# A change to a kernel

A Trainium2 kernel in raw Bass. Each change is traced through the code before it is run; then its result is given, and at the end why.

## The inputs

From the reference program:

~~~python
D_MODEL = 1024
BATCH = 1
SEQ = 256
DEPTH = 1
N_MIXERS = 2
MLSTM_HEADS = 4
MLSTM_DK = 128
MLSTM_DV = D_MODEL // MLSTM_HEADS
MLSTM_CHUNK = 128
QK_WIDTH = MLSTM_HEADS * MLSTM_DK
V_WIDTH = MLSTM_HEADS * MLSTM_DV
N_GATE_COLS = 4 * MLSTM_HEADS
MLSTM_IN_WIDTH = 2 * QK_WIDTH + 2 * V_WIDTH + N_GATE_COLS
FORGET_BIAS = 3.0
POOL_WINDOWS = (2, 4, 8, 16)
POOL_GROUPS = len(POOL_WINDOWS)
POOL_GROUP_WIDTH = D_MODEL // POOL_GROUPS
D_FF = 4 * D_MODEL
PLE_DIM = 256
N_MLSTM_LAYERS = (DEPTH + N_MIXERS - 1) // N_MIXERS
N_POOL_LAYERS = DEPTH // N_MIXERS
EPS = 1e-6
CHUNK = 64
Q_BLOCK = 128
FOX_HEADS = 8
FOX_HEAD_DIM = 64
FOX_WIDTH = FOX_HEADS * FOX_HEAD_DIM
RWKV_HEADS = 8
RWKV_HEAD_DIM = 64
RWKV_WIDTH = RWKV_HEADS * RWKV_HEAD_DIM
W_LORA = 64
A_LORA = 64
G_LORA = 128
GN_EPS = 64e-5
PEER_HEADS = 8
PEER_N_KEYS = 128
PEER_N_EXPERTS = PEER_N_KEYS * PEER_N_KEYS
PEER_HALF = 128
PEER_TOPK = 16
PEER_TOKEN_BLOCK = 128
DN_ALPHA = (2 * DEPTH) ** 0.25
LN_EPS = 1e-5
def setup_inputs(seed=0):
    out = dict(first_inputs(seed))
    for name, value in second_inputs(seed + 1).items():
        if name != "x":
            out[name + "_2"] = value
    return out
def setup_inputs(seed=0):
    import zlib
    import numpy as np
    out = dict(_drawn_inputs(seed))
    spreads = {}
    factors = {'norm_ple': 5.877,
     'ple_gate_b': 26.945,
     'fox_f_bias_2': 38.144,
     'rwkv_w2_2': 8.0,
     'rwkv_k_k_2': 37.732,
     'rwkv_k_a_2': 3.901,
     'rwkv_ln_g_2': 4.872,
     'rwkv_ln_b_2': 33.527,
     'ln1_b_2': 3.963,
     'ln2_b_2': 5.682}
    for name, (base, spread) in spreads.items():
        noise = np.random.default_rng([zlib.crc32(name.encode()), seed]).standard_normal(out[name].shape)
        drawn = base * np.exp(spread * noise) if base else spread * noise
        out[name] = __import__('jax').numpy.asarray(drawn.astype(out[name].dtype))
    for name, factor in factors.items():
        out[name] = (out[name] * factor).astype(out[name].dtype)
    return out
~~~

## The kernel

This version passes the check below. Parts that the changes do not touch are left out, as marked.

~~~python
from contextlib import ExitStack
import concourse.bass as bass
from concourse import mybir
ALU = mybir.AluOpType
ACT = mybir.ActivationFunctionType
F32 = mybir.dt.float32
F32R = mybir.dt.float32r
BF16 = mybir.dt.bfloat16
U32 = mybir.dt.uint32
AX_X = mybir.AxisListType.X
P = 128
S = 256
NT = S // P
D = 1024
# ... lines 15 to 29 left out
PH, NK, TOPK = 8, 128, 16
LISTS = 2 * PH
SETS = ((96, 32),)
TS = sum(n for _, n in SETS)
TD = S - TS
STEPS = TS
PICKS = sum(P // n for _, n in SETS)
IJG_AT = 13
HOT_END = NK // 4 - 1
HOT_AT = HOT_END - TD // 16
KEPT = 64
W0, W1 = 54, 4 * HOT_AT - 2
EARLY = 8
DOT_AT = [W1 + 1 - EARLY + k for k in range(EARLY)] + [
    4 + k * 54 // (STEPS - EARLY) for k in range(STEPS - EARLY)]
ADD_AT = [64 + k * 58 // STEPS for k in range(STEPS)]
ROWS = 3 if len(SETS) == 1 else 4
# ... lines 47 to 61 left out
COUNTS = [
    ("qk", 8), ("v", 8), ("o", 8), ("mix_out", 8), ("w1", 32), ("w2", 32), ("ple", 2), ("ple_gate", 8),
    ("rwkv", RW_CHUNKS), ("fox_qk", 8), ("fox_v", 4), ("gates", 16), ("p_fox", 4), ("p_rwkv", 4), ("w_o", 8),
    ("keys", 2), ("peer_q", 16), ("u", NK), ("v_table", NK),
# ... lines 66 to 101 left out
def bass_blocks(nc, weights, x_in, p_in, vec_in, rows_in, gate_w_in, lora_in, mb_in, fb_in, out, rest_dram, x2_dram, u_rows):
    with ExitStack() as ctx:
        base = 16512
        slab = ctx.enter_context(nc.sbuf_tensor("slab", [P, 53208], F32))
        def at(name, shape, dt, offset):
            return nc.alloc_sbuf_tensor_at(name, shape, dt, offset=base + offset)
# ... lines 108 to 113 left out
        C0 = 73984
        iota_f = at("iota_f", [P, P], F32, C0)
        ST = at("ST", [P, P], F32, C0 + 512)
        ident = at("ident", [P, P], F32, C0 + 1024)
        vec = at("vec", [P, N_VEC], F32, C0 + 1536)
        RB = at("RB", [P, S], F32, C0 + 2048)
        IT = at("IT", [P, TD], F32, C0 + 3072 + 4 * TD)
        JT = at("JT", [P, TD], F32, C0 + 3072 + 8 * TD)
        GH = at("GH", [P, TD], F32R, C0 + 3072 + 12 * TD)
        GQ = at("GQ", [P, TD], F32, C0 + 3072 + 0 * TD)
        SPARSE = C0 + 3072 + 16 * TD
# ... lines 125 to 131 left out
        fbias = at("fbias", [FH, 1], F32, C0 + 7232)
        mbias = at("mbias", [MH, 4], F32, C0 + 7264)
        eps_c = at("eps_c", [P, 4], F32, C0 + 7296)
# ... lines 135 to 187 left out
        fr = at("fr", [FH, 3, S], F32, C0 + 4160)
# ... lines 189 to 207 left out
        GL = at("GL", [P, NPAIR, NCH], F32, C0 + 7328)
# ... lines 209 to 212 left out
        inv = {k: at(f"inv_{k}", [P, NCH * NPAIR, CH_T], F32, v) for k, v in INV_AT.items()}
        inv["X"] = MINV
        UNITS = NCH * NPAIR // 2
        HU = UNITS // 2
        def product_of(half, h2, crossed):
            rows = slice(64 * (h2 ^ crossed), 64 * (h2 ^ crossed) + 64)
            return PS[rows, 2 * half + h2, 0:HU * CH_T]
        def units_of(half, crossed):
            return slice(UNITS * half + HU * crossed, UNITS * half + HU * crossed + HU)
        VZ = at("VZ", [P, NPAIR, NCH, 2, CH_T], F32, A0 + 8192)
        ZS = at("ZS", [P, NPAIR, RN], F32, A0 + 45056)
        S2 = at("S2", [P, NPAIR, P], F32, A0 + 47104)
        YT = at("YT", [P, 4, S], F32, A0 + 90112)
        YC = at("YC", [P, 4, S], F32, A0 + 94208)
        LG1 = at("LG1", [P, D], F32, A0 + 24576)
        LB1 = at("LB1", [P, D], F32, A0 + 28672)
        HS = at("HS", [P, NK, TD], F32, A0)
        R0 = A0 + 65536
        QH = at("QH", [P, 4, S], F32R, R0)
        QL = at("QL", [P, 4, S], F32R, R0 + 4096)
        KK = at("KK", [P, 2, 2, D], F32R, R0 + 16384)
        SC = at("SC", [P, NT, LISTS, NK], F32, R0 + 32768)
        cand = at("cand", [P, PH, TOPK, TOPK], F32, R0 + 49152)
        rest_q = at("rest_q", [P, 2, S], F32, R0 + 8192)
        tv = at("tv", [P, LISTS, TOPK], F32, R0)
        ti = at("ti", [P, LISTS, TOPK], U32, R0 + 1024)
        tif = at("tif", [P, LISTS, TOPK], F32, R0 + 2048)
        bv = at("bv", [P, NT, PH, TOPK], F32, R0 + 9216)
        be = at("be", [P, NT, PH, TOPK], F32, R0 + 10240)
        bp = at("bp", [P, PH, TOPK], U32, R0 + 3584)
        bai = at("bai", [P, PH, TOPK], U32, R0 + 4096)
        bbi = at("bbi", [P, PH, TOPK], U32, R0 + 4608)
# ... lines 245 to 251 stand in the diff
        LATE = A0 + NK * TD * 4
# ... lines 253 to 258 stand in the diff
        dense_y = at("dense_y", [P, KC, S], F32, A0 + 32768)
        y_low = at("y_low", [P, 2, TD], F32, A0 + 40960)
        parked_rest = [stage, at("stage_odd", [P, 2, NK - KEPT, 8], F32, A0)]
        unit = at("unit", [P, P], F32, C0 + 1024)
        group_sum = at("group_sum", [P, len(SETS), P], F32, C0 + 1536)
        PS = ctx.enter_context(nc.psum_tensor("PS", [P, 8, 512], F32))
        iota_ps = PS[:, 3, S:S + P]
        found = PS[:, 4:8, :].rearrange("p b n -> p (b n)")
        sems = {}
        def sem(name):
            name = LATER[name][0] if name in LATER else name
            if name not in sems:
                sems[name] = ctx.enter_context(nc.semaphore(name))
            return sems[name]
        def late_at(name, value):
            return value + LATER[name][1]
        w_landed = [sem(f"w_landed{i}") for i in range(RING)]
        w_hi, w_lo, w_used = sem("w_hi"), sem("w_lo"), sem("w_used")
        def col(name, c):
            k = VEC[name] + c
            return vec[:, k:k + 1]
        def four(bank):
            return PS[:, bank:bank + 2, :].rearrange("p b (a s) -> p (b a) s", a=2)
        def tile_pair(t, b):
            return PS[:, 4 - 4 * t + b, 0:S].rearrange("p (c s) -> p c s", c=2)
        def chunked(x):
            return x.rearrange("p c (n t) -> p (c n) t", t=CH_T)
        def part(x, k):
            return x[:, :, :, k, :].rearrange("p q c t -> p (q c) t")
        def w1_bank(m):
            return (4, 5, 2, 3)[m % 4]
        def second_bank(i):
            return 0 if i == 2 else 4 + i % 3
# ... lines 292 to 301 left out
        def made(c, part_):
            b = 4 + 2 * (c % 2)
            return PS[:, b:b + 2, :].rearrange("p b (a l j) -> p l j (b a)", a=2, l=2)[:, part_]
        def at_token(x, t):
            return x[:, t:t + 1] if isinstance(t, int) else x[:, bass.ds(t, 1)]
# ... lines 307 to 331 left out
        def _(pool):
            made = sem("pool_made")
            count = [0]
            def link(ins):
                count[0] += 1
                ins.then_inc(made, 1)
                pool.wait_ge(made, count[0])
# ... lines 339 to 342 left out
            keep(ident[:, :], [[-1, P]], 0, 1, ALU.is_equal)
            nc.gpsimd.memset(eps_c[:, 1:2], GN_EPS).then_inc(sem("consts_ready"), 1)
            link(nc.gpsimd.memset(plain(sel4[:, :, :]), 1.0))
            keep(sel4[0:32, :, :], [[-1, MH], [0, P]], 0, 1, ALU.is_equal)
            keep(sel4[32:32 + MH, :, :], [[-1, MH], [0, P]], 0, 1, ALU.is_equal)
# ... lines 348 to 360 left out
            keep(sel8[0:64, :, :], [[-1, FH], [0, P]], 0, 1, ALU.is_equal)
            keep(sel8[64:64 + FH, :, :], [[-1, FH], [0, P]], 0, 1, ALU.is_equal)
# ... lines 363 to 371 left out
            link(nc.gpsimd.memset(blk_ones[64:128, 64:128], 1.0))
            link(nc.gpsimd.memset(blk16[:, :], 1.0))
            for half in range(2):
                v = blk16[64 * half:64 * half + 64, :]
                keep(v, [[-BLK, 64 // BLK], [0, BLK]], 0, 1, ALU.is_ge)
                keep(v, [[BLK, 64 // BLK], [0, BLK]], BLK - 1, -1, ALU.is_ge)
            link(nc.gpsimd.memset(head_of[:, :, :], 1.0))
            keep(head_of[:, :, :], [[2 * RN, NPAIR], [-RN, RH]], 0, 1, ALU.is_ge)
            keep(head_of[:, :, :], [[-2 * RN, NPAIR], [RN, RH]], RN - 1, -1, ALU.is_ge)
            link(nc.gpsimd.memset(resets[:, :], 1.0))
            link(nc.gpsimd.memset(resets[:, :].rearrange("p (c t) -> p c t", t=CH_T)[:, :, 0:1], 0.0))
            nc.gpsimd.iota(iota_f[:, :], [[1, P]], base=0, channel_multiplier=0,
                           allow_small_or_imprecise_dtypes=True).then_inc(sem("consts_ready"), 1)
            keys = FIRST["keys"] // RING
            with pool.Fori(early, keys) as i:
                for slot in range(RING):
                    split_low(i * RING + slot, slot)
            for n in range(keys * RING, (keys + 1) * RING):
                pool.wait_ge(w_hi, n + 1)
                nc.gpsimd.tensor_tensor(low_of(n), RAW[:, n % RING, :], plain(high_of(n)), ALU.subtract).then_inc(w_lo, 1)
            full = FIRST["v_table"] // RING
            U0, V0 = FIRST["u"], FIRST["v_table"]
            assert (U0 + W0) % RING == 0 and (U0 + W1) % RING == 0
            with pool.Fori(keys + 1, (U0 + W0) // RING) as i:
                for slot in range(RING):
                    split_low(i * RING + slot, slot)
            value_rows = weights.rearrange("n p d -> (n p) d")
            def gather(n):
                if n >= ROWS:
                    pool.wait_ge(sem("row_added"), late_at("row_added", n - ROWS + 1))
                table, k = (u_rows, n) if n < STEPS else (value_rows, n - STEPS)
                nc.gpsimd.indirect_dma_start(
                    out=gathered[:, n % ROWS, :], out_offset=None, in_=table,
# ... lines 405 to 411 stand in the diff
                for slot in range(RING):
                    split_low(i * RING + slot, slot)
            for n in range(full * RING, FIRST["v_table"]):
                split_low(n, n % RING)
            pool.wait_ge(w_used, V0)
            link(nc.gpsimd.memset(unit[:, :], 1.0))
            keep(unit[:, :], [[-1, P]], 0, 1, ALU.is_equal)
            link(nc.gpsimd.memset(group_sum[:, :, :], 0.0))
            for s, (first, n) in enumerate(SETS):
# ... lines 421 to 427 stand in the diff
                    nc.gpsimd.memset(dense_y[:, :, TD:S], 0.0).then_inc(sem("units_ready"), 1)
        @block.scalar
        def _(act):
            A = nc.scalar.activation
            feed_at = [0]
            def split_high(n, slot, used=None):
                act.wait_ge(w_landed[slot], landed_value(n))
                if used is not None:
                    act.wait_ge(w_used, used)
                nc.scalar.copy(high_of(n), RAW[:, slot, :]).then_inc(w_hi, 1)
            def landed_value(n):
                return 16 * (n // RING + 1)
            def feed(last):
                while feed_at[0] <= min(last + RING - 1, N_ITEMS - 1):
                    n = feed_at[0]
                    keys = FIRST["keys"] <= n < FIRST["keys"] + 2
                    split_high(n, n % RING, n + 1 - RING if n >= RING and not keys else None)
                    feed_at[0] += 1
            def used(n):
                feed(n)
                act.wait_ge(w_used, n + 1)
            act.dma_start(vec[:, :], vec_in).then_inc(sem("vec_landed"), 16)
            act.dma_start(gw[:, :, :], gate_w_in).then_inc(sem("gw_landed"), 16)
            act.dma_start(mbias[:, :], mb_in).then_inc(sem("gw_landed"), 16)
            act.dma_start(fbias[:, :], fb_in).then_inc(sem("gw_landed"), 16)
            def root(src, dst, msem):
                act.wait_ge(sem("ms_ready"), msem)
                A(dst, src, ACT.Sqrt).then_inc(sem("sq_ready"), 1)
            def root_table():
                A(ST[:, 127:128], ST[:, 127:128], ACT.Sqrt)
            def sumsq(r, g, tile_ready):
                k = slice(g * 512, (g + 1) * 512)
                for t in range(NT):
# ... lines 461 to 498 left out
            for rows, r in ((brow, 1), (nfin, 0)):
                act.dma_start(rows[:, :], rows_in[r:r + 1, :].broadcast_to([P, D])).then_inc(sem("params_landed"), 16)
# ... lines 501 to 761 left out
            act.dma_start(LG1[:, :], rows_in[2:3, :].broadcast_to([P, D])).then_inc(sem("ln_landed"), 16)
            act.dma_start(LB1[:, :], rows_in[3:4, :].broadcast_to([P, D])).then_inc(sem("ln_landed"), 16)
# ... lines 764 to 783 left out
            def tile_high(t, pairs):
                tokens = slice(t * P, (t + 1) * P)
                for b in pairs:
                    act.wait_ge(sem("tr_ready"), 4 * (T_X2 + t) + b + 1)
                    nc.scalar.copy(XH[:, 2 * b:2 * b + 2, tokens], tile_pair(t, b)).then_inc(
# ... lines 789 to 809 left out
            nc.scalar.copy(iota_ps, iota_f[:, :]).then_inc(sem("iota_out"), 1)
# ... lines 811 to 813 left out
            def u_evac(i, half):
                act.wait_ge(w_used, U0 + 4 * i + 2 * half + 2)
                A(HS[:, bass.ds(4 * i + 2 * half, 2), :], PS[:, half, :].rearrange("p (j s) -> p j s", j=2)[:, :, 0:TD],
                  ACT.Gelu).then_inc(sem("u_bank_free"), 1)
            def park(i, b):
                act.wait_ge(sem("gated"), 4 * i + (2 * b + 2))
                block_ = 2 * i + b
                act.dma_start(rest_dram[bass.ds(block_, 1)].rearrange("a p n -> p (a n)"),
                              stage[:, b, :, :].rearrange("p j a -> p (j a)")).then_inc(sem(f"parked{b}"), 16)
            def rest_high(i, c, first=False):
                act.wait_ge(sem("hot_used"), 8 * i + (2 * c + 2))
                if c % 2 == 0 and not first:
                    act.wait_ge(sem(f"parked{c // 2}"), 16 * i)
                nc.scalar.copy(stage[:, c // 2, :, 4 * (c % 2):4 * (c % 2) + 4],
                               made(c, 0)[:, KEPT:NK]).then_inc(sem("rest_high"), 1)
# ... lines 829 to 864 left out
            for first, n in SETS:
                for g in range(P // n):
                    act.dma_start(chosen[n * g:n * g + n, :, picked:picked + n],
                                  found_late[first:first + n, :, n * g:n * g + n]).then_inc(sem("chosen_landed"), 16)
                picked += n
            act.wait_ge(sem("x2_stored"), 16)
            for s, (first, n) in enumerate(SETS):
                for g in range(P // n):
                    act.dma_start(x_late[s][n * g:n * g + n, :], x2_dram[first:first + n, D:2 * D]).then_inc(
                        sem("chosen_landed"), 16)
            nc.scalar.copy(IT[:, :], PS[:, 2, 0:TD])
            nc.scalar.copy(JT[:, :], PS[:, 2, S:S + TD])
            nc.scalar.copy(GH[:, :], PS[:, 3, 0:TD]).then_inc(sem("ijgT_ready"), 1)
            with act.Fori(IJG_AT, HOT_AT) as i:
                u_body(i)
            u_body(HOT_AT, parks=0)
            with act.Fori(HOT_AT + 1, HOT_END) as i:
                u_body(i, parks=1)
            rest_high(TD // 16 - 1, 3)
            V0 = FIRST["v_table"]
            def value_high(j):
                slot = (V0 + j) % RING
                act.wait_ge(w_landed[slot], 16 * ((V0 + j) // RING + 1))
                act.wait_ge(w_used, V0 + j + 1 - RING)
                nc.scalar.copy(WH[:, slot, :], RAW[:, slot, :]).then_inc(w_hi, 1)
            def c_high(j):
                if j >= RING:
                    act.wait_ge(w_used, V0 + j + 1 - RING)
                nc.scalar.copy(CHL[j % RING][:, 0, :], HS[:, j, 0:TD]).then_inc(sem("ch_ready"), 1)
            def fetch(r):
                act.dma_start(parked_rest[r % 2][:, :, :, :].rearrange("p b j a -> p b (j a)"),
                              rest_dram[2 * r:2 * r + 2].rearrange("b p n -> p b n")).then_inc(sem(f"fetched{r % 2}"), 16)
            last_u = NK // 4 - 1
            assert HOT_END == last_u
            value_high(0)
            value_high(1)
            u_evac(last_u, 0)
            park(TD // 16 - 1, 1)
            act.wait_ge(sem("gated"), TD // 4)
            value_high(2)
            for j in range(2):
                c_high(j)
            u_evac(last_u, 1)
            value_high(3)
            for j in range(2, 4):
                c_high(j)
            for b in range(2):
                act.wait_ge(sem(f"parked{b}"), 16 * (TD // 16))
            fetch(0)
            for j in range(RING, NK):
                value_high(j)
                if j == KEPT:
                    act.wait_ge(sem("rest_gated"), TD // 16)
                c_high(j)
                if j == 8:
                    fetch(1)
                r = (j - 9) // 4
                if j >= 9 and j % 4 == 1 and r + 2 < TD // 16:
                    act.wait_ge(sem("rest_gated"), r + 1)
                    fetch(r + 2)
                if j == 61:
                    act.wait_ge(sem("row_added"), late_at("row_added", STEPS))
                    A(h_s[:, :], dots[:, :], ACT.Gelu).then_inc(sem("late_hidden"), 1)
                if j == 44:
                    act.wait_ge(w_used, V0 + 40)
                    act.wait_ge(sem("x2_stored"), 16)
                    act.dma_start(LG2[:, :], rows_in[4:5, :].broadcast_to([P, D])).then_inc(sem("ln_landed"), 16)
                    act.dma_start(LB2[:, :], rows_in[5:6, :].broadcast_to([P, D])).then_inc(sem("ln_landed"), 16)
                    act.dma_start(HY[:, :, :].rearrange("p t d -> p (t d)"), x2_dram).then_inc(sem("x2_back"), 16)
            for ch in range(KC):
                act.wait_ge(sem("chunk_done"), late_at("chunk_done", ch + 1))
                if ch >= 2:
                    act.wait_ge(sem("chunk_summed"), late_at("chunk_summed", ch - 1))
                nc.scalar.copy(y_low[:, ch % 2, :], PS[:, ch, TD:2 * TD]).then_inc(sem("y_low_ready"), 1)
            layer_norm(1, 11)
        @block.tensor
        def _(pe):
            mm = nc.tensor.matmul
# ... lines 943 to 952 left out
            def roots_as_row(r, bank):
                pe.wait_ge(sem("rs_ready"), r + 1)
                for t in range(NT):
                    k = 16 + 2 * r + t
                    last = mm(PS[:, bank, t * P:(t + 1) * P], ST[:, k:k + 1].broadcast_to([P, P]), ident[:, :],
# ... lines 958 to 961 left out
            def split(pairs, dst, start, stop):
                for k, (a, b) in enumerate(pairs):
                    last = mm(dst, a, b, start=start and k == 0, stop=stop and k == len(pairs) - 1)
# ... lines 965 to 995 left out
            def item_w(n, bank, chunks=range(KC), ready=None):
                pe.wait_ge(w_lo, n + 1)
                both = PS[:, bank, :].rearrange("p (a s) -> p a s", a=2)
                for k in chunks:
# ... lines 1000 to 1002 left out
                    mm(both, wh, XHL[:, :, k, :], start=(k == 0), stop=False)
                    last = mm(PS[:, bank, 0:S], wl, XH[:, k, :], start=False, stop=(k == KC - 1))
# ... lines 1005 to 1025 left out
            def gate_rows(m):
# ... lines 1027 to 1029 left out
                if m == 3:
                    wait("grow_ready", 1)
                    for c in range(4):
                        last = mm(PS[0:MH, 1 + c // 2, (c % 2) * S:(c % 2 + 1) * S], ident[0:16, 4 * c:4 * c + 4],
# ... lines 1034 to 1062 left out
            def scores(h):
                wait("sm_ready", 2 * h - 2)
                for sb in range(NT):
                    last = mm(PS[:, 4 + h % 2, sb * S:(sb + 1) * S], qkT[:, MH + h, sb * P:(sb + 1) * P],
# ... lines 1067 to 1071 left out
                mm(PS[:, 6 + h % 2, :], sel4[:, h, :], GRS[:, :, :], start=True, stop=True).then_inc(sem("mb_mm"), 1)
            def numerators(e):
# ... lines 1074 to 1077 left out
                for t in range(NT):
                    sources = range(0, t + 1) if d == 0 else range(t, NT)
                    for sb in sources:
                        last = mm(PS[:, t, 0:MDV + 1], SM[:, e % 2, sb, t * P:(t + 1) * P],
# ... lines 1082 to 1148 left out
            def decay_and_rate():
# ... lines 1150 to 1152 left out
                for c in range(4):
                    mm(four(0)[:, c, :], lora[0:64, 0, c * P:(c + 1) * P], LT[0:64, 0, :], start=True, stop=True)
                    last = mm(four(2)[:, c, :], lora[64:128, 0, c * P:(c + 1) * P], LT[64:128, 0, :], start=True,
                              stop=True)
                last.then_inc(sem("lora_mm"), 1)
            def key_sums():
                wait("kksq_ready", 4)
                wait("consts_ready", 3)
                for c in range(NPAIR):
                    last = mm(PS[0:RH, 7, 0:S], head_of[:, c, :], kk2[:, c, :], start=(c == 0), stop=(c == NPAIR - 1))
                last.then_inc(sem("norm_mm"), 1)
            def key_norms(half):
                wait("rn_ready", 1)
                wait("nk_ready", half)
                for c in range(2):
                    q = 2 * half + c
                    for h2 in range(2):
                        last = mm(PS[64 * h2:64 * h2 + 64, 7, c * S:(c + 1) * S], plain(sel8[0:FH, 2 * q + h2, 0:64]), rn8[:, :],
# ... lines 1171 to 1189 left out
            def r_scores(c):
                wait("pk_ready", c)
                for q in range(NPAIR):
                    for h2 in range(2):
                        rows = slice(64 * h2, 64 * h2 + 64)
                        last = mm(PS[:, 2 + h2, q * P:(q + 1) * P], BK[rows, q, c, :, :].rearrange("p a t -> p (a t)"),
                                  CR[rows, q, c, :, :].rearrange("p a t -> p (a t)"), start=True, stop=True)
                last.then_inc(sem("sc_mm"), 1)
            for m in range(8):
                if m == 6:
                    wait("bonp_ready", 1)
                    for b in range(2):
                        last = mm(PS[:, b, :], blk_ones[:, :], BP[:, 2 * b:2 * b + 2, :], start=True, stop=True)
# ... lines 1203 to 1215 left out
            for c in range(4):
                last = mm(four(0)[:, c, :], lora[:, 1, c * P:(c + 1) * P], LT[:, 1, :], start=True, stop=True)
# ... lines 1218 to 1239 left out
            def f_scores(h):
                b = 64 * (h % 2)
                wait("fnorm_ready", h)
                for t in range(NT):
                    n = (t + 1) * P
                    dst = PS[:, score_bank(h), t * P:t * P + n]
                    mm(dst, fqk[b:b + 64, h // 2, t * P:(t + 1) * P], fqk[b:b + 64, 4 + h // 2, 0:n], start=(t == 0),
                       stop=False, skip_group_check=True)
                mm(PS[:, score_bank(h), 0:384], sel8[:, h, :], frs[:, :], start=False, stop=True,
# ... lines 1249 to 1255 left out
            def f_values(c):
# ... lines 1257 to 1259 left out
                for t in range(NT):
                    for sb in range(t + 1):
                        k = 0 if t == 0 else 1 + sb
                        for h2 in range(2):
                            h = 2 * c + h2
                            last = mm(PS[64 * h2:64 * h2 + 64, 5, (c % 2) * S + t * P:(c % 2) * S + (t + 1) * P],
# ... lines 1266 to 1268 left out
            def inverse_step(k, half):
# ... lines 1270 to 1277 left out
                for u in range(HU):
                    for crossed in range(2):
                        unit = UNITS * half + HU * crossed + u
                        for h2 in range(2):
                            rows = slice(64 * h2, 64 * h2 + 64)
                            right = eye[rows, :] if b == "I" else inv[b][rows, unit, :]
                            last = mm(product_of(half, h2, crossed)[:, u * CH_T:(u + 1) * CH_T],
# ... lines 1285 to 1297 left out
            def state_in(c):
                wait("s_ready", c)
                for q in range(NPAIR):
                    for h2 in range(2):
                        rows = slice(64 * h2, 64 * h2 + 64)
                        dst = PS[rows, 0, q * 64:(q + 1) * 64]
                        if c:
                            mm(dst, CR[:, q, c, 0, :], S2[:, q, rows], start=True, stop=True)
                        last = mm(dst, PK[:, c, h2, q, 0:64], UV[:, c, q, rows], start=(c == 0), stop=True,
                                  skip_group_check=True)
                last.then_inc(sem("z_mm"), 1)
            def solve(c):
                wait("zs_ready", c + 1)
                wait("yt_ready", c)
                for q in range(NPAIR):
                    for h2 in range(2):
                        rows = slice(64 * h2, 64 * h2 + 64)
                        last = mm(PS[rows, h2, S + q * 64:S + (q + 1) * 64], MINV[rows, c * NPAIR + q, :],
                                  ZS[rows, q, :], start=True, stop=True)
                last.then_inc(sem("u_mm"), 1)
            def state_out(c):
                wait("u_ready", c + 1)
                if c < NCH - 1:
                    for q in range(NPAIR):
                        last = mm(PS[:, 2, q * P:(q + 1) * P], BKT[:, c, q, :], UV[:, c, q, :], start=True, stop=True)
                    last.then_inc(sem("su_mm"), 1)
                if c:
                    for q in range(NPAIR):
                        mm(PS[:, 1, q * 64:(q + 1) * 64], S2[:, q, :], CR[:, q, c, 1, :], start=(q == 0), stop=True,
                           skip_group_check=True)
                for q in range(NPAIR):
                    for h2 in range(2):
                        rows = slice(64 * h2, 64 * h2 + 64)
                        last = mm(PS[rows, 1, q * 64:(q + 1) * 64], UV[:, c, q, rows], PK[:, c, h2, q, 64:128],
# ... lines 1332 to 1334 left out
            for h in range(FH):
# ... lines 1336 to 1347 left out
                if h == FH - 1:
                    wait("yt_ready", NCH)
                    for b in range(2):
                        mm(PS[:, b, :], blk_ones[:, :], YT[:, 2 * b:2 * b + 2, :], start=True, stop=True).then_inc(
# ... lines 1352 to 1365 left out
            for b in range(2):
                wait("ysq_ready", b + 1)
                mm(PS[:, 2 + b, :], blk_ones[:, :], T[0][:, 2 * b:2 * b + 2, :], start=True, stop=True).then_inc(
# ... lines 1369 to 1404 left out
                    if t == NT - 1:
                        last.then_inc(w_used, 1 if j < 7 else 3)
                if t == 0:
                    last.then_inc(sem("tile_done"), 1)
            for t in range(NT):
                for c in range(KC):
                    wait("x2_ready", 2 * t + c // 4 + 1)
                    last = tp(tile_pair(t, c // 2)[:, c % 2, :], H[:, t, c * P:(c + 1) * P], ident[:, :])
                    if c % 2:
                        last.then_inc(sem("tr_ready"), 1)
            def list_scores(l):
                pe.wait_ge(w_lo, FIRST["keys"] + 2)
                wait("ql_ready", l + 1)
                wait("list_out", l - 3)
                keys = KK[:, :, l // 8, l % 8 * NK:l % 8 * NK + NK]
                for t in range(NT):
                    h, lo = QH[:, l % 4, t * P:(t + 1) * P], QL[:, l % 4, t * P:(t + 1) * P]
                    dst = PS[:, l % 4, t * 2 * NK:(t + 1) * 2 * NK]
                    mm(dst.rearrange("p (a k) -> p a k", a=2), h, keys, start=True, stop=False)
                    last = mm(dst[:, 0:NK], lo, keys[:, 0, :], start=False, stop=True)
                last.then_inc(sem("sc_mm"), 1)
            for m in range(LISTS):
                wait("ql_ready", m - 3)
                item_w(FIRST["peer_q"] + m, 4 + m % 4,
                       ready=(lambda k: wait("xl_ready", KC * T_X2 + 4 + k // 2 + 1)) if m == 0 else None)
                if m:
                    list_scores(m - 1)
            U0 = FIRST["u"]
            def gates_of(i, c, first=False):
                if not first:
                    pe.wait_ge(sem("gated"), 4 * i + (c - 1))
                elif c >= 2:
                    pe.wait_ge(sem("gated"), c - 1)
# ... lines 1438 to 1444 stand in the diff
                if isinstance(i, int) and i == HOT_AT:
                    if c:
                        gates_of(0, c - 1, first=True)
                elif c:
                    gates_of(i - HOT_AT, c - 1)
                else:
                    gates_of(i - (HOT_AT + 1), 3)
            def u_body(i, gates=range(0)):
                for c in range(4):
                    slot = (U0 + c) % RING
                    if c % 2 == 0:
                        pe.wait_ge(sem("u_bank_free"), 2 * i + (c // 2 - 1)) if not isinstance(i, int) or i else wait("list_out", LISTS - 3 + c // 2)
                    pe.wait_ge(w_lo, 4 * i + (U0 + c + 1))
                    for k in range(KC):
                        if k == KC // 2 and c in gates:
                            gates_behind(i, c)
                        wh, wl = WH[:, slot, k * P:(k + 1) * P], WL[:, slot, k * P:(k + 1) * P]
                        last = split([(wh, XH[:, k, 0:TD]), (wh, XL[:, k, 0:TD]), (wl, XH[:, k, 0:TD])],
                                     PS[:, c // 2, (c % 2) * S:(c % 2) * S + TD], k == 0, k == KC - 1)
                    last.then_inc(w_used, 1)
                    if isinstance(i, int) and (i, c) == (0, 0):
                        list_scores(LISTS - 1)
            u_body(0)
            with pe.Fori(1, IJG_AT) as i:
                u_body(i)
            wait("ijg_ready", late_at("ijg_ready", 1))
            for a in range(3):
                for t in range(NT):
                    k = a * S + t * P
                    last = tp(PS[:, 2 + a // 2, (a % 2) * S + t * P:(a % 2) * S + (t + 1) * P], ijg[:, t, a, :],
                              ident[:, :])
            last.then_inc(sem("ijg_mm"), 1)
            with pe.Fori(IJG_AT, HOT_AT) as i:
# ... lines 1478 to 1486 left out
            def v_chunk(c, ch, start=False, stop=False):
                slot = (V0 + c) % RING
                wh, wl = WH[:, slot, ch * P:(ch + 1) * P], WL[:, slot, ch * P:(ch + 1) * P]
                mm(PS[:, ch, 0:2 * TD], wh, CHL[c][:, :, :].rearrange("p a t -> p (a t)"), start=start, stop=False)
                return mm(PS[:, ch, 0:TD], wl, CHL[c][:, 0, :], start=False, stop=stop)
# ... lines 1492 to 1494 left out
            wait("u_bank_free", NK // 2)
# ... lines 1496 to 1503 left out
            with pe.Fori(1, NK // 4 - 1) as i:
# ... lines 1505 to 1509 left out
            item_ready(NK // 4 - 1, 0)
# ... lines 1511 to 1513 left out
            for c in range(1, RING):
                item_ready(NK // 4 - 1, c)
            def back(ch):
# ... lines 1517 to 1520 left out
                second_tile = mm(PS[:, 2 * g + 1, k], dense_y[:, ch, P:S], unit[:, :], start=(ch % 4 == 0), stop=False)
                if ch == KC - 1:
                    first_tile.then_inc(sem("tile_done"), 1)
            def sparse_back(g):
                wait("row_added", late_at("row_added", 2 * STEPS))
                for s in range(len(SETS)):
                    last = mm(PS[:, 2 * g + 1, :], group_sum[:, s, :], sparse_y[s][:, g * 512:(g + 1) * 512],
                              start=False, stop=(s == len(SETS) - 1))
# ... lines 1529 to 1540 left out
        def _(dve):
# ... lines 1542 to 1695 left out
            def add_to_h(at_, per_group, alpha=None, half=None, bank=lambda g: 2 * (g % 2), groups=range(2)):
                for g in groups:
                    used(at_ + per_group * (g + 1) - 1)
                    for t in range(NT):
# ... lines 1700 to 1703 left out
                        else:
                            sums = ST[:, 80 + 2 * g + t:81 + 2 * g + t]
                            last = V.scalar_tensor_tensor(H[:, t, k], H[:, t, k], alpha[:, t:t + 1], src, ALU.mult, ALU.add,
                                                          accum_out=sums)
# ... lines 1708 to 1843 left out
            def masked_rwkv(c):
# ... lines 1845 to 1848 left out
                for h2 in range(2):
                    rows = slice(64 * h2, 64 * h2 + 64)
                    made = PS[rows, 2 + h2, :].rearrange("p (q n) -> p q n", n=P)
                    for name, mask in (("P0", neg_diag), ("NO", neg_off)):
                        V.tensor_tensor(inv[name][rows, units, :], made[:, :, 0:CH_T],
                                        mask[rows, :].unsqueeze(1).broadcast_to([64, NPAIR, CH_T]),
                                        ALU.mult).then_inc(sem("inv_parts"), 1)
                V.tensor_tensor(PK[:, c, :, :, :].rearrange("p h q n -> p (h q) n"),
                                PS[:, 2:4, :].rearrange("p h (q n) -> p (h q) n", n=P),
                                mask_r[:, :].unsqueeze(1).broadcast_to([P, 2 * NPAIR, P]),
                                ALU.mult).then_inc(sem("pk_ready"), 1)
            def inverse_inputs(half):
                wait("inv_parts", 8 * half + 8)
                units = slice(UNITS * half, UNITS * half + UNITS)
                V.tensor_tensor(MINV[:, units, :], inv["P0"][:, units, :],
                                eye[:, :].unsqueeze(1).broadcast_to([P, UNITS, CH_T]), ALU.add).then_inc(sem("inv_in"), 1)
# ... lines 1865 to 1945 left out
            def next_state(c):
                wait("su_mm", c + 1)
                sums = PS[:, 2, :].rearrange("p (q n) -> p q n", n=P)
                if c:
                    link(V.tensor_tensor(sums, S2[:, :, :], sums, ALU.add))
                    wait("y_mm", c + 1)
                for q in range(NPAIR):
                    last = V.scalar_tensor_tensor(S2[:, q, :], sums[:, q, :], GL[:, q, c:c + 1], blk_ones[:, :],
# ... lines 1954 to 2034 left out
            def tile_low(t):
                tokens = slice(t * P, (t + 1) * P)
                for b in range(4):
                    wait("xh_ready", 8 * T_X2 + 4 * t + b + 1)
                    V.scalar_tensor_tensor(XL[:, 2 * b:2 * b + 2, tokens], tile_pair(t, b), 1.0,
                                           plain(XH[:, 2 * b:2 * b + 2, tokens]), ALU.mult,
# ... lines 2041 to 2065 left out
            for t in range(NT):
# ... lines 2067 to 2078 left out
                best(lambda l: SC[:, t, l, :], lambda l: tv[:, l, :], lambda l: ti[:, l, :], LISTS, NK)
                V.tensor_copy(tif[:, :, :], ti[:, :, :])
                pair = tv[:, :, :].rearrange("p (h two) k -> p h two k", two=2)
                shape = [P, PH, TOPK, TOPK]
                link(V.tensor_tensor(cand[:, :, :, :], pair[:, :, 0, :].unsqueeze(3).broadcast_to(shape),
                                     pair[:, :, 1, :].unsqueeze(2).broadcast_to(shape), ALU.add))
# ... lines 2085 to 2091 left out
                for which, place in ((0, baf), (1, bbf)):
                    flat3 = found.rearrange("p (s a) -> p s a", a=TOPK)
                    by_head = found.rearrange("p (h k a) -> p h k a", h=PH, k=TOPK)
                    wait("iota_out", 1)
                    link(V.tensor_tensor(flat3, iota_ps[:, 0:TOPK].unsqueeze(1).broadcast_to([P, P, TOPK]),
                                         place[:, :, :].rearrange("p h k -> p (h k)").unsqueeze(2).broadcast_to(
                                             [P, P, TOPK]), ALU.is_equal))
                    link(V.tensor_tensor(by_head, by_head,
                                         keys[:, :, which, :].unsqueeze(2).broadcast_to(shape), ALU.mult))
                    link(V.tensor_reduce(ijg[:, t, which, :], flat3, AX_X, ALU.add))
                last = V.tensor_tensor(be[:, t], bv[:, t], bv[:, t, :, 0:1].broadcast_to([P, PH, TOPK]), ALU.subtract)
            last.then_inc(sem("bv_ready"), 1)
            wait("bexp_ready", late_at("bexp_ready", 1))
            both = be[:, :, :, :].rearrange("p t h k -> p (t h) k")
            link(V.tensor_reduce(ST[:, 112:128], both, AX_X, ALU.add))
            link(V.reciprocal(ST[:, 112:128], ST[:, 112:128]))
            for t in range(NT):
                last = V.tensor_tensor(ijg[:, t, 2, :].rearrange("p (h k) -> p h k", h=PH), be[:, t],
                                       ST[:, 112 + 8 * t:120 + 8 * t].unsqueeze(2).broadcast_to([P, PH, TOPK]),
                                       ALU.mult)
            last.then_inc(sem("ijg_ready"), 1)
            wait("ijg_ready", late_at("ijg_ready", 1))
            wait("x2_stored", 16)
            late = slice(64, P)
            link(V.scalar_tensor_tensor(expert[late, :], ijg[late, NT - 1, 1, :], float(NK), ijg[late, NT - 1, 0, :],
                                        ALU.mult, ALU.add))
            V.tensor_scalar(found_late[late, 0, :], expert[late, :], 0.0, None, ALU.add)
            V.tensor_scalar(found_late[late, 1, :], expert[late, :], float(FIRST["v_table"] * P), None, ALU.add)
            V.tensor_copy(gate_late[late, :], ijg[late, NT - 1, 2, :]).then_inc(sem("sparse_ready"), 1)
            def tokens(t, n):
                return slice(t, t + n) if isinstance(t, int) else bass.ds(t, n)
            def one_hots(i, c, first=False):
                for g in range(2):
# ... lines 2125 to 2150 stand in the diff
                V.tensor_tensor(hs, hs, parked_rest[r % 2][:, :, :, :].rearrange("p b j a -> p j b a"),
                                ALU.mult).then_inc(sem("rest_gated"), 1)
            def c_low(j):
                dve.wait_ge(sem("ch_ready"), j + 1)
                V.tensor_tensor(CHL[j % RING][:, 1, :], HS[:, j, 0:TD], plain(CHL[j % RING][:, 0, :]),
                                ALU.subtract).then_inc(sem("cl_ready"), 1)
            def set_of(k):
                return 0 if k < SETS[0][1] else 1
            def dot(k):
                wait(f"row_landed{k % ROWS}", 16 * (k // ROWS + 1))
                V.scalar_tensor_tensor(gathered[:, k % ROWS, :], gathered[:, k % ROWS, :], 1.0, x_late[set_of(k)][:, :],
                                       ALU.mult, ALU.mult, accum_out=dots[:, k:k + 1]).then_inc(sem("row_added"), 1)
            def add_row(k):
                n, y = STEPS + k, sparse_y[set_of(k)]
                if k == 0:
                    wait("late_hidden", late_at("late_hidden", 1))
                    link(V.tensor_tensor(h_s[:, :], h_s[:, :], gate_s, ALU.mult))
                wait(f"row_landed{n % ROWS}", 16 * (n // ROWS + 1))
                wait("row_added", late_at("row_added", n))
                if k in (0, SETS[0][1]):
                    V.tensor_scalar(y[:, :], gathered[:, n % ROWS, :], h_s[:, k:k + 1], None, ALU.mult).then_inc(
                        sem("row_added"), 1)
                else:
                    V.scalar_tensor_tensor(y[:, :], gathered[:, n % ROWS, :], h_s[:, k:k + 1], y[:, :],
                                           ALU.mult, ALU.add).then_inc(sem("row_added"), 1)
            def quotients():
                wait("ijgT_ready", late_at("ijgT_ready", 1))
                link(V.tensor_scalar(GQ[:, :], plain(GH[:, :]), 1e-30, None, ALU.max))
                link(V.reciprocal(GQ[:, :], GQ[:, :]))
                link(V.tensor_tensor(PS[:, 3, 0:TD], PS[:, 3, 0:TD], plain(GH[:, :]), ALU.subtract))
                link(V.tensor_tensor(GQ[:, :], GQ[:, :], PS[:, 3, 0:TD], ALU.mult))
            U0 = FIRST["u"]
            dve.wait_ge(w_lo, U0 + W0)
            for j in range(W0, W1):
# ... lines 2185 to 2190 left out
                for k in range(EARLY):
# ... lines 2192 to 2200 left out
            with dve.Fori(1, TD // 16) as i:
# ... lines 2202 to 2206 left out
            gate(TD // 16 - 1, 3)
# ... lines 2208 to 2214 left out
            for j in range(NK):
                value_low(j)
                c_low(j)
                if j == RING - 1:
                    wait("u_bank_free", NK // 2)
                if rests < TD // 16 and j % 4 == 1 and j > 4:
                    rest_block(rests)
                    rests += 1
                for k in range(EARLY, STEPS):
                    if DOT_AT[k] == j:
                        dot(k)
                for k in range(STEPS):
                    if ADD_AT[k] == j:
                        add_row(k)
            assert rests == TD // 16
            for ch in range(KC):
                wait("y_low_ready", late_at("y_low_ready", ch + 1))
                V.tensor_tensor(dense_y[:, ch, 0:TD], PS[:, ch, 0:TD], y_low[:, ch % 2, :], ALU.add).then_inc(
# ... lines 2233 to 2237 left out
def kernel(**inputs):
# ... lines 2239 to 2242 left out
    def form_a(w):
        k, n = w.shape
# ... lines 2245 to 2251 left out
    parts = {
# ... lines 2253 to 2268 left out
        "keys": a["peer_sub_keys_2"][0].reshape(2, PH, NK, P).transpose(0, 3, 1, 2).reshape(2, P, D),
        "u": a["peer_u_2"][0].reshape(NK, NK, KC, P).transpose(1, 3, 2, 0).reshape(NK, P, D),
        "v_table": a["peer_v_2"][0].reshape(NK, NK, D).transpose(1, 0, 2),
    }
    for name, n in COUNTS:
        assert parts[name].shape == (n, P, D), name
# ... lines 2275 to 2279 left out
    arrays = {
# ... lines 2281 to 2290 left out
        "u_rows": a["peer_u_2"][0].reshape(NK, NK, D).transpose(1, 0, 2).reshape(NK * P, D),
# ... lines 2292 to 2294 left out
    args = [nc.dram_tensor(k, v.shape, mybir.dt.from_np(v.dtype), kind="ExternalInput").ap() for k, v in arrays.items()]
    out = nc.dram_tensor("y", (S, D), F32, kind="ExternalOutput").ap()
    rest = nc.dram_tensor("gates_rest", (TD // 8, P, (NK - KEPT) * 8), F32, kind="Internal").ap()
    x2 = nc.dram_tensor("x2", (P, NT * D), F32, kind="Internal").ap()
    bass_blocks(nc, *args[:-1], out, rest, x2, args[-1])
    r = run_bass_kernel_spmd(nc, [arrays], core_ids=[0])
    return r.results[0]["y"].reshape(1, S, D)
~~~

## The check

Each version is built for the chip and then run in the instruction-level simulator with its race detector on. The run must end, and the outputs must be finite and agree with the reference within bounds. A version can fail by a data race, a semaphore race, a deadlock, NaN or inf, wrong values, a read of memory that it has not written, or a refusal by the build. The simulator fills memory that was never written with NaN and refuses most reads of bytes that still belong to an earlier tile. The race detector takes semaphore waits and drains, with what follows from them, as order. Queue order serves between TensorE's matmuls and transposes, except in the row-tile case below; on another engine it does not order a compute instruction's write after an earlier compute instruction's read, whatever the distance. It also counts as data races, when nothing orders them, two engines on one PSUM bank and 32-partition quadrant, reads included; two matmuls from different row tiles of one tiling mode into one bank and quadrant; and two Pool instructions in which different Q7 cores both read or both write the same 16 partitions, the cores being counted from each operand's start partition. A wait on an engine's compute instruction covers its earlier compute instructions. Most reads of SBUF or PSUM bytes last written under another tensor's name are refused, padding included.

## Change 1, to the kernel above

~~~diff
--- before.py
+++ after.py
@@ -245,7 +245,6 @@
         baf = at("baf", [P, PH, TOPK], F32, R0 + 5120)
         bbf = at("bbf", [P, PH, TOPK], F32, R0 + 5632)
         ijg = at("ijg", [P, NT, 3, P], F32, R0 + 6144)
-        hot_i = at("hot_i", [P, 2, 2, P], F32R, C0 + 1024)
         hot_j = at("hot_j", [P, 2, 2, 2, NK], F32R, 0)
         stage = at("stage", [P, 2, NK - KEPT, 8], F32, 4096)
         CHL = [at(f"CHL{k}", [P, 2, TD], F32R, v) for k, v in enumerate((C0 + 3072, C0 + 3072 + 8 * TD, 0, 8 * TD))]
@@ -253,6 +252,8 @@
         x_late = [at(f"x_late{k}", [P, D], F32, LATE + 4 * D * k) for k in range(len(SETS))]
         sparse_y = [at(f"sparse_y{k}", [P, D], F32, LATE + 4 * D * k) for k in range(len(SETS))]
         gathered = at("gathered", [P, ROWS, D], F32, LATE + 4 * D * len(SETS))
+        hot_i = [at("hot_i_even", [P, 4, P], F32R, C0 + 1024),
+                 at("hot_i_odd", [P, 4, P], F32R, LATE + 4 * D * (len(SETS) + (EARLY + ROWS - 1) % ROWS))]
         HY = at("HY", [P, NT, D], F32, A0 + 16384)
         LG2 = at("LG2", [P, D], F32, A0 + 24576)
         LB2 = at("LB2", [P, D], F32, A0 + 28672)
@@ -405,7 +406,7 @@
                     in_offset=bass.IndirectOffsetOnAxis(ap=chosen[:, n // STEPS, k:k + 1], axis=0)).then_inc(
                         sem(f"row_landed{n % ROWS}"), 16)
             pool.wait_ge(sem("chosen_landed"), late_at("chosen_landed", 16 * 2 * PICKS))
-            for n in range(EARLY + ROWS):
+            for n in range(EARLY + ROWS - 1):
                 gather(n)
             pool.wait_ge(w_lo, U0 + W1)
             with pool.Fori((U0 + W1) // RING, full) as i:
@@ -421,7 +422,7 @@
                 sums = group_sum[:, s, first:first + n]
                 for g in range(P // n):
                     link(nc.gpsimd.tensor_tensor(sums, sums, unit[:, g * n:g * n + n], ALU.add))
-            for n in range(EARLY + ROWS, 2 * STEPS):
+            for n in range(EARLY + ROWS - 1, 2 * STEPS):
                 gather(n)
                 if n == STEPS + ROWS:
                     pool.wait_ge(w_used, V0 + 50)
@@ -1438,7 +1439,7 @@
                 for g in range(2):
                     pe.wait_ge(sem("hot_low"), 8 * i + (2 * c + g + 1))
                     for a in range(2):
-                        last = mm(PS[:, 4 + 2 * (c % 2) + g, a * 2 * NK:(a + 1) * 2 * NK], hot_i[:, g, a, :],
+                        last = mm(PS[:, 4 + 2 * (c % 2) + g, a * 2 * NK:(a + 1) * 2 * NK], hot_i[c % 2][:, 2 * g + a, :],
                                   hot_j[:, g, a, :, :], start=True, stop=True)
                     last.then_inc(sem("hot_used"), 1)
             def gates_behind(i, c):
@@ -2125,26 +2126,31 @@
                     if not first:
                         dve.wait_ge(sem("hot_used"), 8 * i + (2 * c + g - 1))
                     t = 16 * i + (4 * c + 2 * g)
-                    shape = [P, 2, NK]
-                    V.tensor_tensor(hot_i[:, g, :, :], iota_ps.unsqueeze(1).broadcast_to(shape),
-                                    IT[:, tokens(t, 2)].unsqueeze(2).broadcast_to(shape), ALU.is_equal)
+                    if g == 0:
+                        shape = [P, 4, NK]
+                        V.tensor_tensor(hot_i[c % 2][:, :, :], iota_ps.unsqueeze(1).broadcast_to(shape),
+                                        IT[:, tokens(t, 4)].unsqueeze(2).broadcast_to(shape), ALU.is_equal)
                     for a in range(2):
                         last = V.tensor_scalar(hot_j[:, g, a, 0, :], iota_ps, at_token(JT, t + a),
                                                at_token(plain(GH), t + a), ALU.is_equal, ALU.mult)
                     last.then_inc(sem("hot_ready"), 1)
             def gate(i, c, first=False):
                 dve.wait_ge(sem("hot_used"), 8 * i + (2 * c + 2))
-                hs = HS[:, 0:KEPT, tokens(16 * i + 4 * c, 4)]
                 kept, parked = slice(0, KEPT), slice(KEPT, NK)
                 dve.wait_ge(sem("rest_high"), 4 * i + (c + 1))
                 b = 4 + 2 * (c % 2)
                 sums = PS[:, 2, 2 * NK * (c % 2):2 * NK * (c % 2) + 4 * KEPT].rearrange("p (j a) -> p j a", a=4)
+                if c == 2 or c == 0 and not first:
+                    dve.wait_ge(sem("gated"), 4 * i + c)
                 V.tensor_reduce(sums, PS[:, b:b + 2, :].rearrange(
                     "p b (a l j) -> p j (b a) l", a=2, l=2)[:, kept], AX_X, ALU.add).then_inc(sem("sums_ready"), 1)
                 rest = stage[:, c // 2, :, 4 * (c % 2):4 * (c % 2) + 4]
-                V.tensor_tensor(rest, rest, made(c, 1)[:, parked], ALU.add)
-                dve.wait_ge(sem("sums_ready"), 4 * i + (c + 1))
-                V.tensor_tensor(hs, hs, sums, ALU.mult).then_inc(sem("gated"), 1)
+                last = V.tensor_tensor(rest, rest, made(c, 1)[:, parked], ALU.add)
+                if c % 2:
+                    dve.wait_ge(sem("sums_ready"), 4 * i + (c + 1))
+                    hs = HS[:, 0:KEPT, tokens(16 * i + 4 * (c - 1), 8)].rearrange("p j (b a) -> p j b a", b=2)
+                    last = V.tensor_tensor(hs, hs, PS[:, 2, :].rearrange("p (b j a) -> p j b a", b=2, a=4), ALU.mult)
+                last.then_inc(sem("gated"), 1)
             def rest_block(r):
                 wait(f"fetched{r % 2}", 16 * (r // 2 + 1))
                 hs = HS[:, KEPT:NK, 16 * r:16 * r + 16].rearrange("p j (b a) -> p j b a", b=2)
~~~

### Trace

1. The diff, hunk by hunk.
   - `hot_i`, one [P,2,2,P] tensor at C0+1024, is removed.
   - `hot_i` becomes a list: `hot_i_even` [P,4,P] at C0+1024, and `hot_i_odd` [P,4,P] at LATE + 4·D·(len(SETS) + (EARLY+ROWS-1)%ROWS).
   - The early gather loop ends at EARLY+ROWS-1, and the late loop starts there.
   - The PE gate matmuls read `hot_i[c % 2][:, 2*g+a, :]`.
   - `one_hots` writes four tokens of `hot_i` once, at g == 0.
   - `gate` reduces each c into its half of bank 2, multiplies `HS` only at odd c over 8 tokens, moves the `gated` increment of even c to the `rest` add, and adds a wait on `gated`.

2. Addresses. SETS=((96,32),) gives TD=224, STEPS=32, ROWS=3, EARLY=8, HOT_END=31, HOT_AT=17 and W1=66. `hot_i_even` holds 4·128·4 = 2048 bytes, exactly the old `hot_i`. (8+3-1)%3 = 1, so `hot_i_odd` starts at LATE+8192. `gathered` starts at LATE+4096 with rows of 4096 bytes, so `hot_i_odd` is the first half of gathered row 1. No new space is taken.

3. Which gathers touch row 1 (n%3==1): 1, 4, 7, 10. The early loop now issues n=0..9, so 8 sits in row 2 and 9 in row 0, while row 1 is empty after `dot(7)`. Gather 10 is the first of the late loop. Could it land while PE still reads `hot_i_odd`? Pool has passed `pool.wait_ge(w_used, V0)` before. The last gates are `gates_of(i - (HOT_AT + 1), 3)` at i=31, c=0, which is (13,3). They precede the remaining u items on PE, and MATMULs complete in program order, so w_used = V0 comes after them. The late gather is ordered. `unit` and `group_sum` over `hot_i_even` stand behind the same wait.

4. First write of `hot_i_odd`: `one_hots(0,1)`, g=0. Does it race with `dot(7)`, which reads and writes row 1 on DVE? Queue order alone does not serve on DVE. The write follows `dve.wait_ge(sem("hot_used"), 8*i + (2*c+g-1))`, i.e. hot_used >= 1. PE increments that after `hot_low` >= 1, whose producer is not printed; on the natural chain it follows `hot_ready` of `one_hots(0,0)`, g=0, which covers earlier DVE work. This holds if `dot(7)` is issued before that instruction. DOT_AT[7] = 66 while the printed loop runs j = 54..65. The lines that place the eight early dots (2185 to 2200) are left out, so their exact position cannot be read. `for k in range(EARLY)` does stand before the loop from i=1.
   DMA side: `dot(7)` waited row_landed1 >= 48, so gathers 1, 4 and 7 have landed. The race stays a residue resting on unseen lines.

5. Reuse of the two `hot_i` buffers. Writing (c, g=0) overwrites what (c-2, both g) used. PE's hot_used after (c-2,1) is 8i+2c-2, and the wait asks for 8i+2c-1. For (1,0): 7 against the needed 6. For (13,3): 109 against 108. The g=1 matmuls read slots 2 and 3, written at g=0 before that c's `hot_ready` increments. The tokens are IT[t..t+3] with t=16i+4c; slot 2g+a is token 4c+2g+a, agreeing with JT and GH at t+a where t then includes 2g. Neither side loses a token.

6. Operands. The tensor_tensor has one PSUM input (`iota_ps`), one SBUF input and an F32R SBUF output, all [P,4,128]. The stationary operand is [P,128] F32R as before.

7. Does Pool or DVE starve? Gather 10 waits row_added >= 8, which the early dots supply, and w_used V0. `dot(10)` runs at j = 4 + 2·54//24 = 8 in the value phase. The Pool setup before gather 10 needs nothing from DVE's value loop. Gather 11 waits row_added 9, from `dot(8)` at j=4. No cycle forms. row_landed1 for gather 10 reaches 64 only after `dot(7)`'s wait for 48 is past, so no two increments compete for one wait.

8. `gate`, the reuse of bank 2. Half 0 (columns 0..255) is reduced at c=0 and c=2, half 1 at c=1 and c=3; the multiply at odd c reads both.
   - i=0, c=0: nothing read before. c=1: no wait needed; the multiply waits sums_ready >= 2, which covers both reduces.
   - c=2: wait gated >= 2, the c=1 multiply's own increment. c=3: that same wait protects half 1.
   - i=1, c=0: wait gated >= 4, the multiply of (0,3).
   - i=13, c=2: gated >= 54, available after (13,1).
   Each awaited increment comes from an earlier instruction on DVE, given that the gates run in token order, so the self-wait ends.

9. Readers of `gated`. PE's `gates_of(i,c)` waits 4i+c-1, the increment of (i,c-2), before overwriting banks 4+2(c%2). For even c that increment now sits on the `rest` add, after the reduce on DVE; both reads of the banks are done by then. `park(i,b)` waits 4i+2b+2, an odd-c multiply that follows the `rest` add. ACT's `act.wait_ge(sem("gated"), TD // 4)` asks for 56 = 14·4, the last multiply, so `c_high` sees all of `HS`.

10. Indices of the multiply. c=1: tokens 16i..16i+7; c=3: 16i+8..16i+15; at i=13 the slice is 216:224, the end of TD. `PS[:, 2, :]` splits as 2·64·4 = 512, with b the parity of c, j the row and a the token. The reduce stored half c%2 as (j a), matching. Both sides are [P,64,2,4], the rank `rest_block` also uses. Only one input is PSUM.

11. Bank 2 against other engines: ACT's copies of `IT` and `JT` from it precede `ijgT_ready`, which `quotients` waits on; u matmuls use banks 0 and 1, gates 4 to 7. The reduce and multiply are both DVE, so no second engine enters the bank meanwhile.

12. Weighing: buffer counts, semaphore totals, token ranges and bank 2 reuse all close. The riskiest new access is the first write of `hot_i_odd` over gathered row 1; `hot_used` >= 1 closes it provided the early dots precede the first one-hots, which the omitted lines decide. The late side closes on `pool.wait_ge(w_used, V0)`. The forecast is a pass, with a data race as the remaining risk.

Verdict before the run: it passes the check (chance of passing: 77 in 100).

### Result

The version passed the check.

## Why change 1 passed

A near version failed with a data race:

~~~text
RaceCondition: Single-core race (core 0)
WRITE(hot_i_odd_193) without proper synchronization with prior op WRITE(gathered_191) that updates row_landed2 to 48, but this WRITE only waited on row_landed2 >= 32. The prior op is SDMA packets on SWDGE queue 0 (qPoolDynamic) engines 0,1,2,3,4,5,6,7,8,9,10,11,12,13,14,15 (#8 on engine 0).
Prior Instruction I-473 :  PL DMACopy out=[dt.float32@gathered_191_set+2048:[[3072, 128], [1, 1024]]] in=[dt.float32@u_rows_set:[[1024, 16384], [1, 1024]], dt.uint32@chosen_63_set+8:[[96, 128], [1, 1]], R[Pool_last_index_471]] queue=qPoolDynamic mode=Copy oob_is_err=True cce_op=AluOpType.bypass single_packet=False ant_dge_precooked=False  update:S[row_landed2]+=16
[cut]
~~~

From that version to this one:

~~~diff
--- before.py
+++ after.py
@@ -254,5 +254,5 @@
         gathered = at("gathered", [P, ROWS, D], F32, LATE + 4 * D * len(SETS))
         hot_i = [at("hot_i_even", [P, 4, P], F32R, C0 + 1024),
-                 at("hot_i_odd", [P, 4, P], F32R, LATE + 4 * D * (len(SETS) + ROWS - 1))]
+                 at("hot_i_odd", [P, 4, P], F32R, LATE + 4 * D * (len(SETS) + (EARLY + ROWS - 1) % ROWS))]
         HY = at("HY", [P, NT, D], F32, A0 + 16384)
         LG2 = at("LG2", [P, D], F32, A0 + 24576)
@@ -902,5 +902,5 @@
             u_evac(last_u, 0)
             park(TD // 16 - 1, 1)
-            act.wait_ge(sem("gated"), TD // 4 + 1)
+            act.wait_ge(sem("gated"), TD // 4)
             value_high(2)
             for j in range(2):
@@ -2141,14 +2141,15 @@
                 b = 4 + 2 * (c % 2)
                 sums = PS[:, 2, 2 * NK * (c % 2):2 * NK * (c % 2) + 4 * KEPT].rearrange("p (j a) -> p j a", a=4)
+                if c == 2 or c == 0 and not first:
+                    dve.wait_ge(sem("gated"), 4 * i + c)
                 V.tensor_reduce(sums, PS[:, b:b + 2, :].rearrange(
                     "p b (a l j) -> p j (b a) l", a=2, l=2)[:, kept], AX_X, ALU.add).then_inc(sem("sums_ready"), 1)
                 rest = stage[:, c // 2, :, 4 * (c % 2):4 * (c % 2) + 4]
-                V.tensor_tensor(rest, rest, made(c, 1)[:, parked], ALU.add).then_inc(sem("gated"), 1)
+                last = V.tensor_tensor(rest, rest, made(c, 1)[:, parked], ALU.add)
                 if c % 2:
                     dve.wait_ge(sem("sums_ready"), 4 * i + (c + 1))
                     hs = HS[:, 0:KEPT, tokens(16 * i + 4 * (c - 1), 8)].rearrange("p j (b a) -> p j b a", b=2)
                     last = V.tensor_tensor(hs, hs, PS[:, 2, :].rearrange("p (b j a) -> p j b a", b=2, a=4), ALU.mult)
-                    if isinstance(i, int) and (i, c) == (TD // 16 - 1, 3):
-                        last.then_inc(sem("gated"), 1)
+                last.then_inc(sem("gated"), 1)
             def rest_block(r):
                 wait(f"fetched{r % 2}", 16 * (r // 2 + 1))
~~~

The riskiest place is the first write of `hot_i_odd`, which borrows a row of `gathered` while gathers may still be in flight. The early loop issues n = 0 to 9, so row 2 receives gathers 2, 5 and 8, row 0 receives 0, 3, 6 and 9, and row 1 only 1, 4 and 7. `dot(7)` consumes the last of row 1 after waiting for `row_landed1` at 48. The offset `(EARLY + ROWS - 1) % ROWS` is 10 % 3 = 1, exactly that row. Gather 10, the next one for it, comes after `pool.wait_ge(w_used, V0)`.

The near version used `ROWS - 1`, which is row 2. Its message names a copy to `gathered` at element 2048 with index column 8, so gather 8, which raises `row_landed2` to 48. The write of `hot_i_odd` had waited only for 32, the value `dot(5)` needs; `dot(8)` comes in the value phase. The rule is the message's: a write must be ordered after the completion of an earlier DMA that writes the same bytes, for instance by a wait for its full increment. The Trainium skill states the same for DMA completion.

The changed `gated` lines guard bank 2: a reduce at c = 2 waits for the multiply at c = 1. Without that wait the near version likely also raced there; the part of the message shown does not report it.

On a chip. No chip run of this version is shown, and a pass in the simulator leaves that open.

The trace in hindsight. The forecast was right. Step 3 decided it, by placing gathers 8 and 9 in rows 2 and 0 and leaving row 1 empty after `dot(7)`; step 8 closed the other real risk, bank 2. No step changes the outcome, but step 9 overstates one point: `gated` at 56 covers only the rows of `HS` below `KEPT`, and the rest wait on `rest_gated` at j = `KEPT`. Step 4 rested on left-out lines for where the early dots stand and for the producer of `hot_low`. The pass settles that doubt for the simulator's race detector, and the near message agrees, since that write was already ordered after `row_landed2` at 32. Step 3's place for the last gates also leans partly on unprinted tensor-engine lines.

To carry over. When a buffer is laid over one slot of a DMA ring, list which transfers have been issued but not yet consumed at its first write, and check that the chosen slot has none, and that its next transfer is held until the last read.
